# A change to a kernel

A Trainium2 kernel in raw Bass. Each change is traced through the code before it is run; then its result is given, and at the end why.

## The inputs

From the reference program:

~~~python
D_MODEL = 1024
BATCH = 1
SEQ = 256
DEPTH = 2
N_MEM = 256
A_HEADS = 4
A_QK_DIM = 64
A_V_DIM = 2 * A_QK_DIM
A_QK_COLS = A_HEADS * 2 * A_QK_DIM
A_WIDTH = A_HEADS * A_V_DIM
POOL_WINDOWS = (2, 4, 8, 16)
POOL_GROUPS = len(POOL_WINDOWS)
POOL_GROUP_DIM = (D_MODEL // 2) // POOL_GROUPS
POOL_WIDTH = POOL_GROUPS * POOL_GROUP_DIM
EVEN_IN = 2 * A_QK_COLS + A_WIDTH + POOL_WIDTH
EVEN_MIX = A_WIDTH + POOL_WIDTH
CONV_WIDTH = 3
CONV_DIM = D_MODEL
X_HEADS = 4
X_HEAD_DIM = D_MODEL // X_HEADS
D_FF = 4 * D_MODEL
REL_BUCKETS = 32
REL_MAX_EXACT = REL_BUCKETS // 2
REL_MAX_DIST = 128
Q_BLOCK = 128
N_EVEN = (DEPTH + 1) // 2
N_ODD = DEPTH // 2
EPS = 1e-6
DEPTH_2 = 1
FOX_HEADS = 8
FOX_HEAD_DIM = 64
FOX_WIDTH = FOX_HEADS * FOX_HEAD_DIM
RET_HEADS = 4
RET_HEAD_DIM = 128
RET_WIDTH = RET_HEADS * RET_HEAD_DIM
MIX_WIDTH = FOX_WIDTH + RET_WIDTH
D_FF_2 = 4 * D_MODEL
RET_CHUNK = 128
ROPE_BASE = 10000.0
N_MOD = 6
IN_COLS = 4 * FOX_WIDTH + FOX_HEADS + 4 * RET_WIDTH
def setup_inputs(seed=0):
    out = dict(first_inputs(seed))
    for name, value in second_inputs(seed + 1).items():
        if name != "x":
            out[name + "_2"] = value
    return out
def setup_inputs(seed=0):
    import zlib
    import numpy as np
    out = dict(_drawn_inputs(seed))
    spreads = {}
    factors = {'mem_norm_g': 8.0,
     'norm_xattn_g': 8.0,
     'final_norm_g': 2.728,
     'lambda_q1': 8.0,
     'subln_g': 4.621,
     'q_norm_gain_2': 8.0,
     'k_norm_gain_2': 8.0,
     'fox_out_gain_2': 30.102,
     'ret_out_gain_2': 27.244}
    for name, (base, spread) in spreads.items():
        noise = np.random.default_rng([zlib.crc32(name.encode()), seed]).standard_normal(out[name].shape)
        drawn = base * np.exp(spread * noise) if base else spread * noise
        out[name] = __import__('jax').numpy.asarray(drawn.astype(out[name].dtype))
    for name, factor in factors.items():
        out[name] = (out[name] * factor).astype(out[name].dtype)
    return out
~~~

## The kernel

This version passes the check below. Parts that the changes do not touch are left out, as marked.

~~~python
from contextlib import ExitStack
import math
import numpy as np
import concourse.bass as bass
from concourse import mybir
F32 = mybir.dt.float32
F32R = mybir.dt.float32r
BF16 = mybir.dt.bfloat16
ALU = mybir.AluOpType
ACT = mybir.ActivationFunctionType
AX_X = mybir.AxisListType.X
P = 128
D = 1024
S = 256
T = S // P
KC = D // P
NB = 512
HC = KC // 2
# ... lines 19 to 65 left out
UNIT = {}
UNITS = []
NAME = []
for _name, _list in SECTIONS:
    UNIT[_name] = len(UNITS)
# ... lines 71 to 73 left out
NH = 2 * NU
# ... lines 75 to 97 left out
    def at(self, label):
        return self.sem, self.value[label]
    def up(self, label):
        assert self.order[self.raised] == label, (self.order[self.raised], label)
        self.raised += 1
        return self.sem, 1
# ... lines 104 to 133 left out
for _name, _n in (("subln", 1), ("pool_scale", 4), ("conv", 24), ("qg", 1), ("kg", 1), ("foxg", 4),
# ... lines 135 to 142 left out
def program(nc, ctx, d, out):
# ... lines 144 to 147 left out
    def signal(name, labels):
        return Signal(sem(name), labels)
    raw = sb("raw", [P, RING, HC, NB])
    hi = sb("hi", [P, RING, HC, NB], F32R)
    lo = sb("lo", [P, RING, HC, NB], F32R)
    xt = sb("xt", [P, KC, 2, S], F32R)
    xt_hi, xt_lo = xt[:, :, 0, :], xt[:, :, 1, :]
    yt_hi = sb("yt_hi", [P, KC, S], F32R)
    yt_lo = sb("yt_lo", [P, KC, S], F32R)
    with nc.sbuf_tensor("mt", [P, KC, 2, S], F32R) as mt:
        mt_hi, mt_lo = mt[:, :, 0, :], mt[:, :, 1, :]
    late = sb("late", [P, 4096])
    key_scale = late[:, 0:S]
# ... lines 161 to 181 left out
    gain_col, q_scale = sb("gain_col", [P, KC]), sb("q_scale", [P, T])
    ps = ctx.enter_context(nc.psum_tensor("ps", [P, 8, NB], F32))
# ... lines 184 to 191 left out
    def cut(ap, a):
        return ap.rearrange("p (a b) -> p a b", a=a)
# ... lines 194 to 197 left out
    q_t, k_t, v_nat = w(0, 4, S), w(1024, 4, S), w(2048, T, NB)
    bias1, bias0 = w(3072, 4, S), w(4096, 4, P)
    kv_k, kv_v = w(5120, KC, S), w(7168, T, D)
# ... lines 201 to 203 left out
    gain, gain_rows = w(9216, D), w(9216, P)[0:KC]
# ... lines 205 to 207 left out
    cq_t, p_t = w(0, KC, S), w(2048, 2, 4, P)
# ... lines 209 to 243 left out
    chunk_landed = [sem(f"first_chunks_landed{n}") for n in range(HC)]
# ... lines 245 to 256 left out
    EARLY = [("mix0", t) for t in range(T)] + [("mem", t) for t in range(T)]
    SQ_ORDER = []
    for _n in STATS:
        if _n not in ("final", "mix2"):
            SQ_ORDER += [(_n, t, b) for t in range(T) for b in range(2)]
    ROOT_ORDER = [(n, t) for n, t, b in SQ_ORDER if b == 1]
    squares = signal("squares_summed", SQ_ORDER)
    mean_done = signal("mean_done", [x for x in ROOT_ORDER if x[0] != "mlp2"])
# ... lines 265 to 271 stand in the diff
    vec_step, act_step = sem("vector_step"), sem("scalar_step")
    set_up = sem("constants_set")
    bias_masked = signal("bias_masked", [0, 1])
    pool_y_ready = signal("pool_y_ready", [0, 1])
    YT = [("pool", 0), ("pool", 1), ("conv", 0), ("conv", 1)]
# ... lines 277 to 335 left out
    def fill(label):
        return fills[label][1]
    def read(label):
        n, _, k = fills[label]
        return freed[n], k
    def free(label):
        return freed[fills[label][0]], 1
    def bank(label):
        return ps[:, fills[label][0], :]
    def turn_bank(t, j):
        return 4 + 2 * (T - 1 - t) + j
    MERGED = []
    for _u in range(NU):
        name = NAME[_u]
        if (name in ("q0", "q1")
                or name in ("conv", "l0_q", "kv1a", "kv1b")
                or (name in ("mlp0", "mlp1", "mlp2") and (_u - UNIT[name]) % 4 < 2
                    and (int(name[3]), (_u - UNIT[name]) // 4, (_u - UNIT[name]) % 4) not in BY_TILE)):
            MERGED.append(_u)
    low_kept = signal("low_kept", [(u, n) for u in MERGED for n in range(2)])
    ADA_AT = [(0, 1), (0, 2), (1, 0), (1, 1), (1, 2), (2, 1), (2, 2), (3, 1)]
    QUERIES = [UNIT[n] + a for n in ("q0", "q1") for a in range(2)]
    block = ctx.enter_context(nc.Block())
    @block.tensor
    def _(pe):
        XT, YT_, MT = (xt_hi, xt_lo, xt), (yt_hi, yt_lo), (mt_hi, mt_lo, mt)
        def claim(n, label):
            if claims[n]:
                pe.wait_ge(freed[n], claims[n])
            claims[n] += 1
            fills[label] = (n, None, claims[n])
            return ps[:, n, :]
# ... lines 368 to 372 left out
        def used(mm, u, b, label=None):
# ... lines 374 to 383 left out
        def unit_w(u, x, banks, waits=((), ()), hooks={}):
            for b in range(2):
                slot = POS[(u, b)] % RING
                for j in range(4):
                    if (b, j) in hooks:
                        hooks[b, j]()
                    if j == 0:
                        need(u, b)
                        wait_all(waits[b])
                    if b == 0 and j % 2 == 0:
                        claim(banks[j // 2], ("u", u, j // 2))
                    o = ps[:, banks[j // 2], (j % 2) * S:(j % 2 + 1) * S]
                    for k in range(HC):
                        c = b * HC + k
                        for n, (xs, ws) in enumerate(((x[0], hi), (x[0], lo), (x[1], hi))):
                            mm = pe.matmul(o, ws[:, slot, k, j * P:(j + 1) * P], xs[:, c, :],
                                           start=(c == 0 and n == 0 and j % 2 == 0),
                                           stop=(c == KC - 1 and n == 2), skip_group_check=True)
                    if b == 1 and j == 1:
                        filled_by(mm, ("u", u, 0))
                used(mm, u, b, ("u", u, 1) if b else None)
        def unit_m(u, x, banks, waits=((), ()), hooks={}):
            def upper(b, j):
                if b == 0:
                    claim(banks[j], ("u", u, j))
                for k in range(HC):
                    mm = pe.matmul(ps[:, banks[j], :], hi[:, POS[(u, b)] % RING, k, j * P:(j + 1) * P],
                                   flat(x[2][:, b * HC + k]), start=(b == 0 and k == 0),
                                   stop=(b == 1 and k == HC - 1), skip_group_check=True)
                return mm
            def lower(b, j):
                for k in range(HC):
                    mm = pe.matmul(ps[:, banks[j], 0:S], lo[:, POS[(u, b)] % RING, k, j * P:(j + 1) * P],
                                   x[0][:, b * HC + k, :], start=False, stop=False, skip_group_check=True)
                return mm
            for b, parts in ((0, (upper, lower)), (1, (lower, upper))):
                for part in parts:
                    for j in range(4):
                        if part is parts[0]:
                            if j == 0:
                                need(u, b)
                                wait_all(waits[b])
                        if part is upper and (b, j) in hooks:
                            hooks[b, j]()
                        mm = part(b, j)
                        if b == 1 and part is upper and j < 3:
                            filled_by(mm, ("u", u, j))
                used(mm, u, b, ("u", u, 3) if b else None)
        def tile_half(u, b, x, t, n, first, last, hooks={}, key=None, lower=None):
            slot = POS[(u, b)] % RING
            for k in range(HC):
                if key + (k,) in hooks:
                    hooks[key + (k,)]()
                c = b * HC + k
                for i, (xs, ws) in enumerate(((x[0], hi), (x[0], lo), (x[1], hi))):
                    if lower is not None and k == 0 and i == 2:
                        pe.wait_ge(*lower)
                    mm = pe.matmul(ps[:, n, :], xs[:, c, t * P:(t + 1) * P], ws[:, slot, k, :],
                                   start=(first and k == 0 and i == 0), stop=(last and k == HC - 1 and i == 2),
                                   skip_group_check=True)
            return mm
        def unit_x(u, x, banks, norm=None, hooks={}):
            for t in range(T):
                for b in range(2):
                    if (t, b) in hooks:
                        hooks[t, b]()
# ... lines 450 to 453 left out
                    if b == 0:
                        claim(banks[t], ("u", u, t))
                    mm = tile_half(u, b, x, t, banks[t], b == 0, b == 1, hooks, (t, b),
# ... lines 457 to 461 left out
        def pair(u, waits=((), ()), hooks={}, first=True, last=True):
            for n in range(2):
                need(u + n, 0)
                wait_all(waits[0])
                for t in range(T):
                    if (0, n, t) in hooks:
                        hooks[0, n, t]()
                    if first:
                        claim(2 * t + n, ("pair", u, n, t))
                    mm = tile_half(u + n, 0, YT_, t, 2 * t + n, first, False, hooks, (0, n, t))
                used(mm, u + n, 0)
            for t in range(T):
                for n in range(2):
# ... lines 475 to 477 left out
                    if (1, n, t) in hooks:
                        hooks[1, n, t]()
                    mm = tile_half(u + n, 1, YT_, t, 2 * t + n, False, last, hooks, (1, n, t))
# ... lines 481 to 486 left out
        def transposes(n, t):
            pe.wait_ge(*normed.at((n, t)))
            for j in range(2):
                o = claim(turn_bank(t, j), (n, t, j))
                for k in range(HC):
                    c = j * HC + k
                    mm = pe.transpose(o[:, k * P:(k + 1) * P], hn[:, t, c * P:(c + 1) * P], ident[:, :])
                filled_by(mm, (n, t, j))
        def transposes_by_half(n, t):
            for j in range(2):
                pe.wait_ge(*rows_ready.at((n, t, j)))
                o = claim(turn_bank(t, j), (n, t, j))
                for k in range(HC):
                    c = j * HC + k
# ... lines 501 to 510 left out
        def turn_probs(grp, e, heads, tiles, part=0, n=6):
            o = claim(n, ("t", grp, part))
# ... lines 513 to 515 left out
        def mod_turn(n, b):
            def run():
                pe.wait_ge(*mod_ready.at(n))
                o = claim(b, ("mod", n))
                filled_by(pe.transpose(o[0:24, 0:P], mod[:, 24 * n:24 * n + 24], ident[:, :]), ("mod", n))
            return run
        def bias_rows():
            pe.wait_ge(loaded["rel"], 32)
            o = claim(3, "bias_row")
            filled_by(pe.matmul(o[0:4, 0:384], rel[0:BUCKETS, :], bucket_m[0:BUCKETS, :], start=True, stop=True),
                      "bias_row")
        def first_rows(t):
            pe.wait_ge(loaded[f"x{t}"], 16)
            for n in range(HC):
                o = claim(4 + n, ("mix0", n)) if t == 0 else ps[:, 4 + n, :]
# ... lines 531 to 534 left out
                if t == T - 1:
                    filled_by(mm, ("mix0", n))
        def first_unit(u):
# ... lines 538 to 540 left out
            for c in range(KC):
                b, k = c // HC, c % HC
                if c == 0:
                    pe.wait_ge(*x_hi.at(0))
                    pe.wait_ge(hi_ready, 1)
                    for t in range(T):
                        claim(t, ("u", u, t))
                        product(xt_hi, hi, b, k, c, t, True, False)
                pe.wait_ge(lo_ready, c + 1)
                if c % 2 == 0:
                    pe.wait_ge(*read(("mix0", c // 2)))
                for t in range(T):
                    if c > 0:
                        product(xt_hi, hi, b, k, c, t, False, False)
                    product(xt_hi, lo, b, k, c, t, False, False)
                    mm = product(xt_lo, hi, b, k, c, t, False, c == KC - 1)
                    if c == KC - 1 and t == 0:
                        filled_by(mm, ("u", u, 0))
                if k == HC - 1:
                    used(mm, u, b, ("u", u, 1) if b else None)
        def zero_products(n):
            for _ in range(n):
                pe.matmul(ps[:, 2, 0:P], late[:, 0:P], late[:, P:2 * P], start=True, stop=True, skip_group_check=True)
        def key_scales():
            o = claim(6, "key_scale")
            for t in range(T):
                pe.wait_ge(*rstd_done.at(("mix0", t)))
                c = stat_tiles.index(("mix0", t))
                mm = pe.matmul(o[:, t * P:(t + 1) * P], rstd[:, c:c + 1].to_broadcast((P, P)), ident[:, :],
                               start=True, stop=True, skip_group_check=True)
            filled_by(mm, "key_scale")
        pe.wait_ge(zeroed, 1)
        zero_products(9)
        pe.wait_ge(loaded["ident"], 16)
        first_rows(0)
        pe.wait_ge(loaded["gain_mix0"], 16)
# ... lines 577 to 583 stand in the diff
        unit_w(UNIT["l0_k"], XT, (0, 1), hooks={(0, 2): key_scales})
        pe.wait_ge(loaded["pool"], 32)
        evicted(UNIT["l0_u"])
        for g in range(4):
            n = g // 2
            if g % 2 == 0:
                claim(4 + n, ("pool_t", n))
            for t, ts in ((0, slice(0, P + POOL_REACH)), (1, slice(P, S))):
                mm = pe.matmul(ps[:, 4 + n, (g % 2) * S + ts.start:(g % 2) * S + ts.stop],
# ... lines 593 to 596 left out
        def pooled():
            for g in range(4):
                n = g // 2
                if g % 2 == 0:
                    pe.wait_ge(*read(("pool_t", n)))
                    claim(6 + n, ("pool_y", n))
                mm = pe.matmul(ps[:, 6 + n, (g % 2) * S:(g % 2 + 1) * S], pool_w[:, g, :], pool_t[:, g, :],
                               start=True, stop=True, skip_group_check=True)
                if g % 2 == 1:
                    filled_by(mm, ("pool_y", n))
        unit_x(UNIT["l0_v"], XT, (2, 3),
               hooks={(0, 1): turn("mem")[0], (1, 0): turn("mem")[1], (1, 1): pooled})
        evicted(UNIT["l0_q"])
        evicted(UNIT["l0_k"])
        def diff_scores(g):
            def run():
                hg, qt = g // 2, g % 2
                nk = P * (qt + 1)
                for s in range(2):
                    o = claim(4 + s, ("s", ("d", g), s))
                    r = slice(64 * s, 64 * s + 64)
                    for a in range(2):
                        mm = pe.matmul(o[:, a * S:a * S + nk], q_t[r, 2 * hg + a, qt * P:(qt + 1) * P],
                                       k_t[r, 2 * hg + a, 0:nk], start=True, stop=True, skip_group_check=True)
# ... lines 621 to 627 left out
        def diff_values(g):
            def run():
# ... lines 630 to 633 left out
                if qt == 0:
                    claim(7, ("o", ("d", hg)))
# ... lines 636 to 644 left out
        def diff_rows_turned(hg):
            def run():
                pe.wait_ge(*read(("o", ("d", hg))))
                o = claim(4 + hg, ("do", hg))
# ... lines 649 to 656 left out
        unit_w(kv0, MT, (0, 1), split("mem"), {(0, 2): diff_scores(1), (1, 1): diff_turn(0)})
        unit_w(kv0 + 1, MT, (2, 3), hooks={(0, 0): diff_scores(2), (0, 1): diff_values(0), (0, 2): diff_turn(1),
                                           (1, 0): diff_scores(3), (1, 1): diff_values(1), (1, 3): diff_turn(2)})
        unit_x(kv0 + 2, MT, (0, 1), hooks={(0, 1): diff_values(2), (0, 1, 2): diff_turn(3), (1, 0, 1): diff_values(3),
                                           (1, 1): diff_rows_turned(0)})
        unit_x(kv0 + 3, MT, (2, 3), hooks={(0, 1): diff_rows_turned(1)})
        pair(UNIT["l0_out"], ((yt_ready.at(("pool", 1)),), (read(("do", 0)), read(("do", 1)))))
        def cross(x):
# ... lines 665 to 667 left out
            def scores(hd):
                for n in range(2):
                    pe.wait_ge(*read(("u", u + hd // 2, 2 * (hd % 2) + n)))
                o = claim(4 + hd % 2, ("s", (x, hd)))
# ... lines 672 to 677 left out
            def turns(hd):
                pe.wait_ge(*probs_ready.at((x, hd)))
                e = cut(hn[:, hd // 2, (hd % 2) * NB:(hd % 2 + 1) * NB], 2)
                o = claim(6 + hd % 2, ("t", (x, hd)))
# ... lines 682 to 686 left out
            def values(hd):
                pe.wait_ge(*read(("t", (x, hd))))
                n = 6 + hd % 2 if hd < 2 else 4 + hd % 2
                o = claim(n, ("o", (x, hd)))
# ... lines 691 to 702 left out
            unit_m(u, XT, (6, 7, 4, 5), split(x))
            unit_m(u + 1, XT, (2, 3, 0, 1), hooks={(0, 3): both(scores, 0, 1), (1, 0): both(turns, 0, 1),
                                                   (1, 3): both(values, 0, 1)})
            scores(2)
            hooks = {(0, 0, 0, 1): lambda: scores(3), (0, 1, 0): both(turns, 2, 3), (0, 1, 1): both(values, 2, 3)}
            waits = ((read(("o", (x, 0))), read(("o", (x, 1)))), None)
            return uo, waits, hooks, x
        def cross_out(x, more={}):
            uo, waits, hooks, _ = cross(x)
# ... lines 712 to 715 left out
            pair(uo, (waits[0], ()), {**hooks, (1, 0, 0): late_heads, **more})
        def mlp(m, n, by_tile=False, late={}):
            u0 = UNIT[f"mlp{m}"]
            def hidden_turned(t):
                pe.wait_ge(*hid_sq.at((m, 0, 0, t)))
                o = claim(4 + t, ("hid", m, t))
                for k in range(HC):
                    mm = pe.transpose(o[:, k * P:(k + 1) * P], hn[:, t, k * P:(k + 1) * P], ident[:, :])
                filled_by(mm, ("hid", m, t))
            for j in range(4):
                u = u0 + 4 * j
                w0, w1 = ((hid_ready.at((m, j, c)),) if (m, j, c) not in BY_TILE else None for c in range(2))
                if j == 0 and by_tile:
# ... lines 729 to 731 left out
                    unit_x(u, XT, (0, 1), n, transposes_late)
                    unit_m(u + 1, XT, (2, 3, 6, 7), hooks={(0, 2): lambda: hidden_turned(1)})
                    w0 = (read(("hid", m, 0)), read(("hid", m, 1)))
                elif j == 0:
                    unit_m(u, XT, range(4, 8), split(n))
                    unit_m(u + 1, XT, range(4, 8))
                else:
                    unit_m(u, XT, range(4, 8))
                    unit_m(u + 1, XT, range(4, 8))
                pair(u + 2, (w0, w1), late if j == 3 else {}, first=(j == 0), last=(j == 3))
        pair_late = (1, 1, 1, 2)
        def filler_w(name, n):
            unit_m(UNIT[name], MT, range(4), hooks={(0, 2): turn(n)[0], (0, 3): turn(n)[1]})
        def filler_x(name, n):
            unit_x(UNIT[name], MT, (0, 1), hooks={(0, 1): turn(n)[0], (1, 0): turn(n)[1]})
        filler_w("kv1a", "x0")
        cross_out("x0")
        filler_w("kv1b", "mlp0")
        mlp(0, "mlp0")
        filler_x("kv1c", "mix1")
        for n in range(6):
            unit_m(UNIT["conv"] + n, XT, (2, 3, 0, 1) if n % 2 == 0 else range(4, 8),
                   split("mix1") if n == 0 else ((), ()), {(1, 0): mod_turn(0, 3)} if n == 3 else {})
        pair(UNIT["conv_out"], ((yt_ready.at(("conv", 0)),), (yt_ready.at(("conv", 1)),)))
# ... lines 756 to 758 left out
        unit_x(UNIT["fk"], XT, (0, 1), "mix2", {(1, 0): lambda: transposes_by_half("mix2", 1)})
# ... lines 760 to 798 left out
        def fox_scores(g, b):
            qt, heads = (0, range(4 * g, 4 * g + 4)) if g < 2 else (1, range(2 * (g - 2), 2 * (g - 2) + 2))
            nk = P * (qt + 1)
            def run():
# ... lines 803 to 806 left out
                o = claim(b, ("fs", g))
# ... lines 808 to 820 left out
        unit_x(UNIT["rq"], XT, (2, 3), hooks={(0, 0): together(fox_scores(0, 4), fox_scores(1, 5)),
                                              (0, 1): together(fox_scores(2, 6), fox_scores(3, 7)),
                                              (1, 1): together(fox_scores(4, 4), fox_scores(5, 5))})
        def fox_turned(n, b):
            def run():
                for g in ((0, 1) if n < 2 else (2 + n - 2,)):
                    pe.wait_ge(*read(("fs", g)))
                o = claim(b, ("et", n))
# ... lines 829 to 837 left out
        def fox_values(qt, b):
            def run():
# ... lines 840 to 843 left out
                o = claim(b, ("no", "fo", qt))
# ... lines 845 to 851 left out
        def nat_turned(label, ready, src, t, b):
            def run():
                pe.wait_ge(*ready)
                o = claim(b, label)
# ... lines 856 to 859 left out
        unit_x(UNIT["rk"], XT, (0, 1), hooks={(0, 0): together(fox_turned(0, 6), fox_turned(1, 7)),
# ... lines 861 to 864 left out
        unit_x(UNIT["rv"], XT, (2, 3), hooks={(0, 0): fox_turned(5, 6), (0, 1): fox_values(1, 7), (1, 0): mod_turn(1, 6),
                                              (1, 1): together(*rq_turned)})
        def ret_scores(a):
            def run():
# ... lines 869 to 871 left out
                o = claim(4 + a, ("rs", a))
# ... lines 873 to 876 left out
        unit_x(UNIT["fog"], XT, (0, 1), hooks={(0, 1): together(*rk_turned), (1, 0): together(ret_scores(0), ret_scores(1)),
                                               (1, 1): together(ret_scores(2), ret_scores(3))})
        def ret_values(qt, b):
            def run():
                for t in range(qt + 1):
                    pe.wait_ge(*read(("u", UNIT["rv"], t)))
                o = claim(b, ("no", "ro", qt))
# ... lines 884 to 893 left out
        unit_x(UNIT["rg"], XT, (2, 3), hooks={(0, 1): together(ret_values(0, 4), ret_values(1, 5)),
# ... lines 895 to 927 left out
    def _(act):
# ... lines 929 to 936 left out
        def hi_chunk(p, k):
            halves[0] = p + 1
            act.wait_ge(chunk_landed[2 * p + k // 2], 16)
            act.activation(hi[:, p, k], raw[:, p, k], ACT.Copy).then_inc(hi_ready, 1)
        def first_hi(n):
            label = ("mix0", n)
# ... lines 943 to 950 stand in the diff
            act.wait_ge(landed[p % RING], 16 * landings(p))
            if p >= RING:
                act.wait_ge(half_used, p - RING + 1)
            if ORDER[p][0] - UNIT["out2"] in (0, 1):
                gains = "retg" if ORDER[p][1] else "foxg"
                for k in range(HC):
                    ins = act.activation(hi[:, p % RING, k], raw[:, p % RING, k], ACT.Copy, scale=col(gains, k))
                ins.then_inc(hi_ready, 1)
            elif ORDER[p][0] - UNIT["l0_out"] in (0, 1) and ORDER[p][1] == 1:
                act.wait_ge(*subln_ready.at(0))
                act.activation(hi[:, p % RING], raw[:, p % RING], ACT.Copy, scale=col("subln")).then_inc(hi_ready, 1)
            elif ORDER[p][0] in QUERIES:
                act.activation(hi[:, p % RING], raw[:, p % RING], ACT.Copy, scale=1.0 / 16).then_inc(hi_ready, 1)
            else:
                act.activation(hi[:, p % RING], raw[:, p % RING], ACT.Copy).then_inc(hi_ready, 1)
        def hi_in_pieces(p, name):
# ... lines 967 to 970 left out
            act.activation(hi[:, p % RING, 0:2], raw[:, p % RING, 0:2], ACT.Copy).then_inc(*hi_piece.up(name))
            act.activation(hi[:, p % RING, 2:4], raw[:, p % RING, 2:4], ACT.Copy).then_inc(hi_ready, 1)
# ... lines 973 to 975 left out
        def copy0(u, dst, mid=None, scale=None):
# ... lines 977 to 982 left out
            (act.activation(dst, src, ACT.Copy) if scale is None else act.activation(dst, src, ACT.Copy, scale=scale))\
                .then_inc(*free(("u", u, 0)))
            refill(u, 1)
        def low_parts(u, dst, parts=range(2)):
            for n in parts:
# ... lines 988 to 991 left out
                act.activation(dst[:, 2 * n:2 * n + 2, :], ps[:, b0:b0 + 2, S:NB], ACT.Copy)\
                    .then_inc(*low_kept.up((u, n)))
        def keep_low(u, dst):
            refill(u, 0)
            low_parts(u, dst)
            refill(u, 1)
        def stream(u):
            refill(u, 0)
            refill(u, 1)
        def sum_squares(n, t, b, src):
            c = 2 * stat_tiles.index((n, t)) + b
            junk = late[:, (2 * t + b) * NB:(2 * t + b + 1) * NB] if n == "mlp2" else hn[:, t, b * NB:(b + 1) * NB]
            act.activation(junk, src[:, b * NB:(b + 1) * NB], ACT.Square, scale=1.0 / 32,
# ... lines 1005 to 1009 left out
        def turned_hi_part(n, t, j, dst):
            act.wait_ge(*fill((n, t, j)))
            act.activation(dst[:, j * HC:(j + 1) * HC, t * P:(t + 1) * P], cut(bank((n, t, j)), HC),
                           ACT.Copy).then_inc(*turned_hi.up((n, t, j)))
# ... lines 1014 to 1016 left out
        def keep_turned(grp, dst, part=0):
# ... lines 1018 to 1020 left out
            act.activation(dst, cut(bank(label), 4)[:, 0:n, :], ACT.Copy).then_inc(*free(label))
        def mod_kept(n):
            act.wait_ge(*fill(("mod", n)))
            act.activation(mod_t[n], bank(("mod", n))[0:24, 0:P], ACT.Copy).then_inc(*free(("mod", n)))
        def split_hi(label, dst, src, *wait):
            act.wait_ge(*wait)
            act.activation(dst, src, ACT.Copy).then_inc(*yt_hi_ready.up(label))
        act.dma_start(ident[:, :], d["ident"]).then_inc(loaded["ident"], 16)
        act.dma_start(gain_rows, d["gains"][0].rearrange("(c p) -> c p", c=KC)).then_inc(loaded["gain_mix0"], 16)
        act.wait_ge(*fill("gain_col"))
        act.activation(gain_col[:, :], bank("gain_col")[:, 0:KC], ACT.Copy).then_inc(*free("gain_col"))
        act.wait_ge(*read("gain_col"))
        first_hi(0)
        for c in range(KC):
            hi_chunk(c // HC, c % HC)
            if c % 2 and c + 1 < KC:
# ... lines 1037 to 1039 left out
        act.activation(bias_row[0:4, :], bank("bias_row")[0:4, 0:384], ACT.Copy).then_inc(*free("bias_row"))
        hi_half(3)
        act.dma_start(gain, d["gains"][1:2, :].to_broadcast((P, D))).then_inc(loaded["gain_mem"], 16)
        for t in range(T):
            act.wait_ge(loaded[f"x{t}"], 16)
            for b in range(2):
                sum_squares("mix0", t, b, h[:, t, :])
        act.wait_ge(loaded["ident"], 16)
        for pad in (ff_hi, ff_lo):
            act.activation(pad[:, 64:], ident[:, 0:120], ACT.Copy).then_inc(pad_set, 1)
        act.wait_ge(*lam_sums.at(1))
        for n in range(2):
            act.activation(lam[:, 2 + n:3 + n], lam[:, n:n + 1], ACT.Exp).then_inc(*lam_exp.up(n))
        first_rstd = stat_tiles.index(("mix0", 0))
        copy0(UNIT["l0_u"], u_nat[:, 0, :], lambda: act.wait_ge(*rstd_done.at(("mix0", 0))),
              rstd[:, first_rstd:first_rstd + 1])
        keep_low(UNIT["l0_q"], q_t)
        act.wait_ge(*fill("key_scale"))
        act.activation(key_scale, bank("key_scale")[:, 0:S], ACT.Copy).then_inc(*free("key_scale"))
        act.wait_ge(loaded["mem"], 32)
        for t in range(T):
            for b in range(2):
                sum_squares("mem", t, b, mem_rows[:, t, :])
        stream(UNIT["l0_k"])
        act.wait_ge(bias_stored, 16)
        for b in range(2):
            act.wait_ge(*fill(("pool_t", b)))
            act.activation(pool_t[:, 2 * b:2 * b + 2, :], cut(bank(("pool_t", b)), 2), ACT.Copy)\
                .then_inc(*free(("pool_t", b)))
        for n in range(2):
            act.wait_ge(*read(("u", UNIT["l0_k"], n)))
        turned_hi_parts("mem", 0, mt_hi)
        turned_hi_parts("mem", 1, mt_hi)
        act.wait_ge(*fill(("u", UNIT["l0_v"], 0)))
        act.activation(v_nat[:, 0, :], bank(("u", UNIT["l0_v"], 0)), ACT.Copy,
                       scale=rstd[:, first_rstd:first_rstd + 1]).then_inc(*free(("u", UNIT["l0_v"], 0)))
        for b in range(2):
            label = ("pool_y", b)
            act.wait_ge(*fill(label))
            for a in range(2):
                g = 2 * b + a
                ins = act.activation(pool_y[:, g, :], cut(bank(label), 2)[:, a, :], ACT.Copy,
                                     scale=col("pool_scale", g))
# ... lines 1083 to 1097 left out
        def diff_squares(hg):
            label = ("o", ("d", hg))
            act.wait_ge(*fill(label))
            act.activation(diff_sq[:, hg, :], bank(label), ACT.Square, scale=P ** -0.5).then_inc(*diff_squared.up(hg))
# ... lines 1102 to 1117 left out
        act.activation(kv_k[:, 4:6, :], cut(bank(("u", kv0 + 1, 0)), 2), ACT.Copy).then_inc(*free(("u", kv0 + 1, 0)))
# ... lines 1119 to 1127 left out
        def boundary(n, u, filler, dst):
# ... lines 1129 to 1133 left out
            turned_hi_parts(n, 0, xt_hi)
            refill(u + 1, 1)
            turned_hi_parts(n, 1, xt_hi)
            if filler in MERGED:
                keep_low(filler, dst)
            else:
                copy0(filler, dst)
        def boundary_by_tile(n, u, m):
            residual_squares(n, u, 0)
            if n == "mlp2":
                turned_hi_parts(n, 0, xt_hi)
                residual_squares(n, u, 1)
            else:
                act.wait_ge(*read(("u", u, 1)))
                sum_squares(n, 1, 0, h[:, 1, :])
                turned_hi_parts(n, 0, xt_hi)
# ... lines 1150 to 1152 left out
            turned_hi_parts(n, 1, xt_hi)
            v = UNIT[f"mlp{m}"]
            for t in range(T):
# ... lines 1156 to 1162 left out
                act.activation(yt_hi[:, 0:4, t * P:(t + 1) * P], cut(bank(("hid", m, t)), 4), ACT.Copy)\
                    .then_inc(*hid_hi_tile.up((m, 0, 0, t)))
            refill(v, 1)
        def cross(x):
# ... lines 1167 to 1175 left out
            def keep(hd):
                act.wait_ge(*fill(("t", (x, hd))))
                act.activation(p_t[:, hd % 2], cut(bank(("t", (x, hd))), 4), ACT.Copy).then_inc(*free(("t", (x, hd))))
            def out_hi(hd):
                split_hi((x, hd), yt_hi[:, 2 * hd:2 * hd + 2, :], cut(bank(("o", (x, hd))), 2), *fill(("o", (x, hd))))
            keep_low(u, cq_t[:, 0:4, :])
# ... lines 1182 to 1199 left out
        def mlp(m, done=0):
            for j in range(4):
                u = UNIT[f"mlp{m}"] + 4 * j
                for c in range(2):
                    if (m, j, c) in BY_TILE:
                        continue
                    keep_low(u + c, cut(hn[:, c, :], 4))
                    act.wait_ge(*hid_sq.at((m, j, c)))
                    act.activation(yt_hi[:, 4 * c:4 * c + 4, :], cut(hn[:, c, :], 4), ACT.Copy)\
# ... lines 1209 to 1213 left out
        boundary("x0", UNIT["l0_out"], UNIT["kv1a"], kx)
# ... lines 1215 to 1244 left out
        act.activation(ff_hi[:, 0:64], ff_raw, ACT.Copy).then_inc(*ff_hi_ready.up(0))
        mlp(1)
        def final_squares(x, t, b):
# ... lines 1248 to 1255 left out
            act.activation(late[:, n * NB:(n + 1) * NB], src, ACT.Square, scale=1.0 / 32,
# ... lines 1257 to 1262 left out
        turned_hi_parts("mix2", 0, xt_hi)
# ... lines 1264 to 1266 left out
        turned_hi_parts("mix2", 1, xt_hi)
        for t in range(T):
            act.wait_ge(*fin_r.at(("1", t)))
            act.activation(h[:, t, :], hgn[:, t, :], ACT.Copy, scale=rstd[:, 14 + t:15 + t]).then_inc(*h_scaled.up(t))
        refill(u + 1, 1)
        def head_squares(x, t, label, width):
# ... lines 1273 to 1276 left out
            act.activation(squares_of(x, t), bank(label), ACT.Square, scale=width ** -0.5)\
# ... lines 1278 to 1286 left out
        act.activation(lf_a[0:8], lf_a[0:8], ACT.Exp, scale=-1.0).then_inc(*lf_act.up("exp"))
# ... lines 1288 to 1291 left out
        act.activation(lf_nat, bank("lf")[:, 0:16], ACT.Copy).then_inc(*free("lf"))
        head_squares("fq", 1, ("u", UNIT["fq"], 1), 64)
        refill(UNIT["fq"], 0)
        def aug_kept(t):
            act.wait_ge(*gk_ready.at(0))
            for i in range(2):
                label = ("aug", "fk", t, i)
                act.wait_ge(*fill(label))
                act.activation(fk_t[0:65, 4 * i:4 * i + 4, t * P:(t + 1) * P], cut(bank(label)[0:65], 4), ACT.Copy,
                               scale=gk[0:65, :]).then_inc(*free(label))
# ... lines 1302 to 1304 left out
        def tile_copy(u, t, dst):
            label = ("u", UNIT[u], t)
            act.wait_ge(*fill(label))
            act.activation(dst, bank(label), ACT.Copy).then_inc(*free(label))
# ... lines 1309 to 1319 left out
        def fox_kept(n):
# ... lines 1321 to 1323 left out
            act.activation(dst, cut(bank(label), 4), ACT.Copy).then_inc(*free(label))
# ... lines 1325 to 1345 left out
        def rope_kept(x, t, dst):
            label = ("rt", x, t)
            act.wait_ge(*fill(label))
            act.activation(dst[:, :, t * P:(t + 1) * P], cut(bank(label), 4), ACT.Copy).then_inc(*free(label))
# ... lines 1350 to 1382 left out
    def _(dve):
        steps = [0]
        halves = [0]
        def step(ins, wait=True):
# ... lines 1387 to 1389 left out
                dve.wait_ge(vec_step, steps[0])
        def lo_chunk(p, k):
            halves[0] = p + 1
            dve.wait_ge(hi_ready, HC * p + k + 1)
# ... lines 1394 to 1402 stand in the diff
        def lo_half(p):
            assert p == halves[0]
            halves[0] += 1
            dve.wait_ge(hi_ready, split_count(p))
            if ORDER[p][0] - UNIT["out2"] in (0, 1):
                gains = "retg" if ORDER[p][1] else "foxg"
                for k in range(HC):
# ... lines 1410 to 1426 left out
        def lo_piece(p, ks, name):
            assert p == halves[0]
            if ks[1] < HC:
# ... lines 1430 to 1436 left out
            if ks[1] < HC:
# ... lines 1438 to 1443 left out
        def copy1(u, dst, mid=None, scale=None):
# ... lines 1445 to 1450 left out
            (dve.tensor_copy(dst, src) if scale is None else dve.tensor_scalar(dst, src, scale, None, ALU.mult))\
                .then_inc(*free(("u", u, 1)))
            refill(u, 1)
        def sums(u, dst, parts=range(4)):
            for n in parts:
                label = ("u", u, n)
                dve.wait_ge(*low_kept.at((u, n // 2)))
                dve.tensor_tensor(dst[:, n, :], bank(label)[:, 0:S], dst[:, n, :], ALU.add).then_inc(*free(label))
        def keep_sums(u, dst):
            refill(u, 0)
            sums(u, dst)
# ... lines 1462 to 1476 left out
        def scaled_row(n, t, src):
            c = stat_tiles.index((n, t))
            dve.wait_ge(*rstd_done.at((n, t)))
            if n == "mix0" or n == "mem" or n in GAINS:
# ... lines 1481 to 1483 left out
        def turned_lo_part(n, t, j, dst, upper):
            dve.wait_ge(*turned_hi.at((n, t, j)))
            part = (slice(None), slice(j * HC, (j + 1) * HC), slice(t * P, (t + 1) * P))
            dve.tensor_tensor(dst[part], cut(bank((n, t, j)), HC), upper[part].bitcast(F32),
# ... lines 1488 to 1500 left out
        for c in range(KC):
            lo_chunk(c // HC, c % HC)
            if c % 2 and c + 1 < KC:
# ... lines 1504 to 1522 left out
        first_rstd = stat_tiles.index(("mix0", 0))
        copy1(UNIT["l0_u"], u_nat[:, 1, :], lambda: dve.wait_ge(*rstd_done.at(("mix0", 1))),
              rstd[:, first_rstd + 1:first_rstd + 2])
        keep_sums(UNIT["l0_q"], q_t)
        dve.wait_ge(*rstd_done.at(("mix0", 0)))
        dve.tensor_scalar(q_scale[:, :], rstd[:, first_rstd:first_rstd + T], 64.0 ** -0.5, None, ALU.mult)\
            .then_inc(*q_scaled.up(0))
        for t in range(T):
            scaled_row("mem", t, mem_rows)
        refill(UNIT["l0_k"], 0)
        dve.wait_ge(*read("key_scale"))
        for n in range(2):
            label = ("u", UNIT["l0_k"], n)
            dve.wait_ge(*fill(label))
            dve.tensor_tensor(k_t[:, 2 * n:2 * n + 2, :], cut(bank(label), 2),
                              key_scale.rearrange("p (a b) -> p a b", a=1).to_broadcast((P, 2, S)), ALU.mult)\
                .then_inc(*free(label))
        refill(UNIT["l0_k"], 1)
        turned_lo_parts("mem", 0, mt_lo, mt_hi)
        turned_lo_parts("mem", 1, mt_lo, mt_hi)
        for b in range(2):
            part = (slice(None), slice(2 * b, 2 * b + 2), slice(None))
            split_lo(("pool", b), part, pool_y[part])
        dve.wait_ge(*bias_masked.at(1))
        dve.wait_ge(*lam_ready.at(0))
# ... lines 1548 to 1589 left out
        def diff_rows(hg):
            label = ("o", ("d", hg))
            dve.wait_ge(*diff_root.at(hg))
            r = diff_r[:, 4 * hg:4 * hg + 4].rearrange("p (a b) -> p a b", b=1).to_broadcast((P, 4, P))
# ... lines 1594 to 1600 left out
        label = ("u", UNIT["l0_v"], 1)
# ... lines 1602 to 1632 left out
        def boundary(n, u, filler, dst, early=True):
# ... lines 1634 to 1643 left out
            turned_lo_parts(n, 0, xt_lo, xt_hi)
            refill(u + 1, 1)
            turned_lo_parts(n, 1, xt_lo, xt_hi)
# ... lines 1647 to 1650 left out
        def boundary_mlp2(u):
# ... lines 1652 to 1666 left out
            def rows(t, b):
# ... lines 1668 to 1670 left out
                dve.wait_ge(*rstd_done.at(("mlp2", t)))
# ... lines 1672 to 1685 left out
            turned_lo_part("mlp2", 0, 0, xt_lo, xt_hi)
            gated_in(1, 1)
            turned_lo_part("mlp2", 0, 1, xt_lo, xt_hi)
# ... lines 1689 to 1944 left out
        label = ("u", UNIT["fv"], 1)
# ... lines 1946 to 1987 left out
        label = ("u", UNIT["rv"], 1)
# ... lines 1989 to 2041 left out
    def _(gp):
# ... lines 2043 to 2046 left out
        def load_gain(n):
            g = GAINS.index(n)
            gp.dma_start(gain, d["gains"][g:g + 1, :].to_broadcast((P, D))).then_inc(loaded["gain_" + n], 16)
        def root(n, t):
# ... lines 2051 to 2055 left out
            gp.tensor_tensor(rstd[:, c:c + 1], stat[:, 2 * c:2 * c + 1], power[:, :], ALU.pow)\
                .then_inc(*rstd_done.up((n, t)))
# ... lines 2058 to 2063 left out
        gp.wait_ge(chunk_landed[HC - 1], 16)
        gp.dma_start(cols[:, :], d["cols"]).then_inc(loaded["consts"], 16)
        gp.dma_start(lam_in, d["lam"].to_broadcast((P, 4, 64))).then_inc(loaded["lam"], 16)
# ... lines 2067 to 2091 left out
        gp.dma_start(c_act, d["c"].to_broadcast((P, D))).then_inc(loaded["c"], 16)
        def diff_roots(hg):
# ... lines 2094 to 2097 left out
            gp.tensor_tensor(n, m, power[:, :].to_broadcast((P, 4)), ALU.pow).then_inc(*diff_root.up(hg))
# ... lines 2099 to 2138 left out
        def head_roots(x, t):
# ... lines 2140 to 2156 left out
            gp.tensor_tensor(r, m, power[:, :].to_broadcast((P, c)), ALU.pow).then_inc(*head_root.up((x, t)))
# ... lines 2158 to 2175 left out
        for t in range(T):
            c = stat_tiles.index(("mlp2", t))
            gp.wait_ge(*mlp2_mean.at(t))
            gp.tensor_tensor(rstd[:, c:c + 1], stat[:, 2 * c:2 * c + 1], power[:, :], ALU.pow)\
                .then_inc(*rstd_done.up(("mlp2", t)))
def kernel(**inputs):
# ... lines 2182 to 2194 left out
    stream = _np.stack([weights[n][D * r:D * (r + 1), NB * c:NB * (c + 1)] for n, r, c in UNITS])
    stream = stream.reshape(NH, HC, P, NB).transpose(0, 2, 1, 3)
# ... lines 2197 to 2227 left out
~~~

## The check

Each version is built for the chip and then run in the instruction-level simulator with its race detector on. The run must end, and the outputs must be finite and agree with the reference within bounds. A version can fail by a data race, a semaphore race, a deadlock, NaN or inf, wrong values, a read of memory that it has not written, or a refusal by the build. The simulator fills memory that was never written with NaN and refuses most reads of bytes that still belong to an earlier tile.

## Change 1, to the kernel above

~~~diff
--- before.py
+++ after.py
@@ -265,7 +265,7 @@
     rstd_done = signal("rstd_done", ROOT_ORDER)
     normed = signal("normed", [x for x in norm_tiles if x[0] not in ("mix0", "mix2", "mlp2")])
     turned_hi = signal("transposed_hi", [(n, t, j) for n, t in norm_tiles if n != "mix0" for j in range(2)])
-    x_hi = signal("first_rows_hi", range(HC))
+    x_hi = signal("first_rows_hi", range(KC))
     zeroed = sem("zeroed")
     q_scaled = signal("query_scale", [0])
     pad_set = sem("pad_set")
@@ -577,7 +577,7 @@
         o = claim(3, "gain_col")
         filled_by(pe.transpose(o[:, 0:KC], gain_rows, ident[0:KC, 0:KC]), "gain_col")
         first_rows(1)
-        zero_products(3)
+        zero_products(1)
         bias_rows()
         first_unit(UNIT["l0_u"])
         unit_m(UNIT["l0_q"], XT, (4, 5, 2, 3))
@@ -943,8 +943,8 @@
             act.wait_ge(*fill(label))
             for k in range(2):
                 c = 2 * n + k
-                op = act.activation(xt_hi[:, c, :], cut(bank(label), 2)[:, k, :], ACT.Copy, scale=gain_col[:, c:c + 1])
-            op.then_inc(*x_hi.up(n))
+                act.activation(xt_hi[:, c, :], cut(bank(label), 2)[:, k, :], ACT.Copy, scale=gain_col[:, c:c + 1])\
+                    .then_inc(*x_hi.up(c))
         def hi_half(p):
             assert p == halves[0]
             halves[0] += 1
@@ -1394,9 +1394,9 @@
             dve.tensor_tensor(lo[:, p, k], raw[:, p, k], hi[:, p, k].bitcast(F32), ALU.subtract).then_inc(lo_ready, 1)
         def first_lo(n):
             label = ("mix0", n)
-            dve.wait_ge(*x_hi.at(n))
             for k in range(2):
                 c = 2 * n + k
+                dve.wait_ge(*x_hi.at(c))
                 op = dve.scalar_tensor_tensor(xt_lo[:, c, :], cut(bank(label), 2)[:, k, :], gain_col[:, c:c + 1],
                                               xt_hi[:, c, :].bitcast(F32), ALU.mult, ALU.subtract)
             op.then_inc(*free(label))
~~~

### Trace

1. The hunks in order.
 - `x_hi = signal("first_rows_hi", range(HC))` becomes `range(KC)`: labels 0..3 become 0..7 on one semaphore.
 - `zero_products(3)` becomes `zero_products(1)` after `first_rows(1)`: two fewer dummy matmuls into `ps[:, 2, 0:P]`, bank 2.
 - `first_hi(n)`: each of the two ScalarE activations on `xt_hi[:, c, :]` now increments by `x_hi.up(c)`; previously one increment per pair.
 - `first_lo(n)`: the wait `x_hi.at(n)` before the loop becomes `x_hi.at(c)` inside it, before each VectorE instruction that writes `xt_lo[:, c, :]`.

2. Label order. `up` asserts `self.order[self.raised] == label`. `first_hi(0)` raises 0, 1; `first_hi(1)` raises 2, 3; then 4, 5 and 6, 7. The loop `for c in range(KC): hi_chunk(...)`, with `if c % 2 and c + 1 < KC:` and a left-out body, fits first_hi calls at c = 1, 3, 5, giving n = 1, 2, 3. Eight raises match `range(KC)`, so the assert holds. With increments of one, label c should be value c + 1, as `return self.sem, 1` suggests; the constructor of `value` is left out.

3. Who else waits on `x_hi`? In the printed code: `first_lo`, and `first_unit` with `pe.wait_ge(*x_hi.at(0))`. The latter is not in the diff, yet its meaning changes. Before, value 1 meant xt_hi chunks 0 and 1 were written; now value 1 means only chunk 0.

4. Does TensorE read chunk 1 too early? At c == 0 it reads `product(xt_hi, hi, b, k, 0, t, ...)`, chunk 0 only. Then `pe.wait_ge(lo_ready, 1)` and, since c % 2 == 0, `pe.wait_ge(*read(("mix0", 0)))`. That last is the freed semaphore of bank 4, raised by `op.then_inc(*free(label))` on the second VectorE instruction of `first_lo(0)`, which itself waited for x_hi value 2. Hence before any c = 1 product, xt_hi chunk 1 has been written, through VectorE, and both xt_lo chunks have landed. For c = 2, `read(("mix0", 1))` follows value 4; for c = 6, `read(("mix0", 3))` follows value 8. Chunk 1's xt_hi is reached only after that read at c = 0. This is closed by the `if c % 2 == 0` wait.

5. Does the increment on only the last of `first_lo`'s instructions cover the first? That line is unchanged: two VectorE instructions, one FIFO queue as the Trainium skill's PSUM page states for VectorE, with the increment on the second. Between them now stands a wait, which adds only delay. The two write different chunks of xt_lo and the second does not read the first's output.

6. PSUM conflict on bank 4 + n: can VectorE now read the bank while ScalarE reads it? Formerly VectorE waited for x_hi after both ScalarE reads of `bank(label)`. Now at c = 0 VectorE waits for value 1 and reads `cut(bank(label), 2)[:, 0, :]`, bank 4 columns 0..255, all 128 partitions. On ScalarE the second activation of `first_hi(0)` reads `[:, 1, :]`, bank 4 columns 256..511. No wait stands between the two activations, so the second starts right after the first. The Trainium skill's PSUM page says ScalarE read with VectorE read on one bank × quadrant raises `PSUM_COLLISION`, even at disjoint columns.

7. Does any line order that pair? ScalarE's second activation waits only on `fill(label)`, already met. VectorE's first instruction waits on value 1 only, raised at completion of the first activation. `lo_chunk` between calls waits `hi_ready`, which precedes or follows the whole helper; for n = 0 the placement of `first_lo(0)` is left out. Could an unseen prior VectorE wait always cover value 2? Before `first_lo(0)`, the left-out lines could hold the constants' setup, but nothing printed waits on the second activation. For n = 1..3, VectorE at `first_lo(n)` follows `lo_chunk` on hi_ready 2n, which ScalarE raises before or around `first_hi(n)`, so the overlap recurs there.

8. The fewer zero products: they are on bank 2, whose values nobody reads; the next printed claims are bank 3 by `bias_rows` and banks 0, 1 in `first_unit`. Same engine, only timing. `late[:, 0:2P]` was filled before `zeroed`. No fault.

9. Weighing: semaphore values and data dependences agree; no wait is circular. The finding is bank 4 + n, read by ScalarE and VectorE with nothing ordering the reads, which were formerly serialised by the end-of-pair increment. The timing makes overlap nearly sure, since the second activation starts as the first ends. Whether the check counts two reads of disjoint columns as a conflict is the residual doubt; its data-race class includes PSUM bank conflicts. The forecast is a data race on bank 4 in `first_hi(0)`/`first_lo(0)`.

Verdict before the run: it fails with a data race (chance of passing: 22 in 100).

### Result

The version failed with a data race.

~~~text
PsumBankConflict: PSUM bank conflict (core 0): DVE READ(ps) and the earlier Activation READ(ps) both use PSUM bank 4, partitions 0-31, and nothing orders them: the earlier instruction is Activation instruction #5 and engine DVE is only synchronized with Activation instructions through #4.
Prior Instruction I-6756 : ACT Activation out=[dt.float32r@xt_set+512:[[4096, 128], [1, 256]]] in=[dt.float32@ps_set+2304:[[4096, 128], [1, 256]], 0, dt.float32@gain_col_set+1:[[8, 128], [1, 1]], 0] func=ActivationFunctionType.Copy  update:S[first_rows_hi]++1
Current Instruction I-7989 : DVE TensorScalarPtr wait:S[first_rows_hi]>=1 out=[dt.float32r@xt_set+256:[[4096, 128], [1, 256]]] in=[dt.float32@ps_set+2048:[[4096, 128], [1, 256]], dt.float32@gain_col_set:[[8, 128], [1, 1]], dt.float32@xt_set:[[4096, 128], [1, 256]]] op0=AluOpType.mult reverse0=False op1=AluOpType.subtract reverse1=False apply_transpose=False is_tensor_scalar_addr=False is_scalar_tensor_tensor=True is_tensor_tensor_scan=False negate_second_output=False 
~~~

## Why change 1 failed

Another version passed the same check. Against the failing version (the hunks that bear on the fault; 6 others are left out):

~~~diff
--- before.py
+++ after.py
@@ -265,7 +265,8 @@
     rstd_done = signal("rstd_done", ROOT_ORDER)
     normed = signal("normed", [x for x in norm_tiles if x[0] not in ("mix0", "mix2", "mlp2")])
     turned_hi = signal("transposed_hi", [(n, t, j) for n, t in norm_tiles if n != "mix0" for j in range(2)])
-    x_hi = signal("first_rows_hi", range(KC))
+    keys_scaled = signal("keys_scaled", range(1))
+    x_hi = signal("first_rows_hi", range(HC))
     zeroed = sem("zeroed")
     q_scaled = signal("query_scale", [0])
     pad_set = sem("pad_set")
@@ -943,8 +945,8 @@
             act.wait_ge(*fill(label))
             for k in range(2):
                 c = 2 * n + k
-                act.activation(xt_hi[:, c, :], cut(bank(label), 2)[:, k, :], ACT.Copy, scale=gain_col[:, c:c + 1])\
-                    .then_inc(*x_hi.up(c))
+                op = act.activation(xt_hi[:, c, :], cut(bank(label), 2)[:, k, :], ACT.Copy, scale=gain_col[:, c:c + 1])
+            op.then_inc(*x_hi.up(n))
         def hi_half(p):
             assert p == halves[0]
             halves[0] += 1
@@ -1394,9 +1396,9 @@
             dve.tensor_tensor(lo[:, p, k], raw[:, p, k], hi[:, p, k].bitcast(F32), ALU.subtract).then_inc(lo_ready, 1)
         def first_lo(n):
             label = ("mix0", n)
+            dve.wait_ge(*x_hi.at(n))
             for k in range(2):
                 c = 2 * n + k
-                dve.wait_ge(*x_hi.at(c))
                 op = dve.scalar_tensor_tensor(xt_lo[:, c, :], cut(bank(label), 2)[:, k, :], gain_col[:, c:c + 1],
                                               xt_hi[:, c, :].bitcast(F32), ALU.mult, ALU.subtract)
             op.then_inc(*free(label))
~~~

The change let VectorE into a bank that ScalarE may still be reading. `first_hi(0)` issues two activations on `bank(("mix0", 0))`, which is `ps[:, 4 + 0, :]`. The first reads columns 0 to 255, the second columns 256 to 511. With `.then_inc(*x_hi.up(c))` on each, `first_rows_hi` reaches 1 when the first completes. `first_lo(0)` then waits only for `x_hi.at(0)` before its first instruction.

The message shows that pair: I-7989, with `S[first_rows_hi]>=1`, reads `ps_set+2048`. I-6756 reads `ps_set+2304` and writes `xt_set+512`, chunk 1. At 512 floats per bank both offsets lie in bank 4. DVE is synchronized with Activation only through #4, and I-6756 is #5.

The rule, in the message and in the Trainium skill's PSUM page, is that two engines may not touch one bank and quadrant unordered. Two reads at disjoint columns count.

The repair puts `op.then_inc(*x_hi.up(n))` after the pair, restores `range(HC)`, and moves `dve.wait_ge(*x_hi.at(n))` ahead of VectorE's loop. VectorE then starts on the bank after both activations, which cures the fault. The original kernel was protected by the same lines.

A chip would be harmed if the reads overlapped: the skill page measures `PSUM_COLLISION` and wrong data for ScalarE-read with VectorE-read. Overlap in this kernel is not run.

The trace in hindsight. The forecast was right. Steps 6 and 7 decided it: bank 4, columns 0 to 255 against 256 to 511, "VectorE's first instruction waits on value 1 only". The message confirms these. Step 2's placement of the `first_hi` calls, step 7's "before or around `first_hi(n)`" and its recurrence for n = 1..3, and step 8's "filled before `zeroed`" rest on left-out lines; the recurrence is not run. Step 9's "nearly sure" is a timing guess that the message does not need. The result settles its doubt: two reads of disjoint columns in one bank do count as a conflict, and no unseen wait ordered `first_lo(0)`.

To carry over. When one increment after a group of PSUM reads is split into an increment per read, check whether the waiting engine then touches the same bank while the remaining reads run. On trn2 two engines' reads of one bank and quadrant conflict even at disjoint columns.
